# A change to a kernel

A Trainium2 kernel in raw Bass. Each change is traced through the code before it is run; then its result is given, and at the end why.

## The inputs

From the reference program:

~~~python
D_MODEL = 1024
BATCH = 1
SEQ = 1024
DEPTH = 1
N_FOX_HEADS = 8
FOX_HEAD_DIM = 64
FOX_WIDTH = N_FOX_HEADS * FOX_HEAD_DIM
N_DIFF_HEADS = 4
DIFF_QK_DIM = 64
DIFF_V_DIM = 2 * DIFF_QK_DIM
DIFF_QK_WIDTH = N_DIFF_HEADS * 2 * DIFF_QK_DIM
DIFF_WIDTH = N_DIFF_HEADS * DIFF_V_DIM
MIX_WIDTH = FOX_WIDTH + DIFF_WIDTH
IN_SIZES = (FOX_WIDTH, FOX_WIDTH, FOX_WIDTH, N_FOX_HEADS,
            DIFF_QK_WIDTH, DIFF_QK_WIDTH, DIFF_WIDTH)
IN_WIDTH = sum(IN_SIZES)
IN_SPLITS = tuple(int(v) for v in np.cumsum(IN_SIZES)[:-1])
ROPE_THETA = 500000.0
ROPE_DIM = DIFF_QK_DIM // 4
D_FF = 2816
FFN_RESIDUAL_WEIGHT = 0.5
Q_BLOCK = 128
RMS_EPS = 1e-6
DEPTH_2 = 2
CHUNK = 64
N_META = 16
EPS = 1e-6
N_EVEN = (DEPTH_2 + 1) // 2
N_ODD = DEPTH_2 // 2
CONV_W = 4
LRU_WIDTH = D_MODEL
LRU_BLOCKS = 4
LRU_BLOCK = LRU_WIDTH // LRU_BLOCKS
RG_LRU_C = 8.0
SSD_WIDTH = D_MODEL
SSD_HEAD_DIM = 64
SSD_HEADS = SSD_WIDTH // SSD_HEAD_DIM
SSD_GROUPS = 2
SSD_HPG = SSD_HEADS // SSD_GROUPS
def setup_inputs(seed=0):
    out = dict(first_inputs(seed))
    for name, value in second_inputs(seed + 1).items():
        if name != "x":
            out[name + "_2"] = value
    return out
def setup_inputs(seed=0):
    import zlib
    import numpy as np
    out = dict(_drawn_inputs(seed))
    spreads = {}
    factors = {'ffn1_post_g': 3.858,
     'mix_post_g': 3.456,
     'fox_forget_b': 8.0,
     'diff_lambda_q1': 8.0,
     'diff_subln_g': 4.391,
     'ffn2_pre_g': 5.502,
     'ffn2_post_g': 7.944,
     'lru_b_a_2': 8.0,
     'lru_b_x_2': 5.633,
     'ssd_d_2': 4.597,
     'ssd_norm_2': 2.852,
     'odd_norm_2': 3.24}
    for name, (base, spread) in spreads.items():
        noise = np.random.default_rng([zlib.crc32(name.encode()), seed]).standard_normal(out[name].shape)
        drawn = base * np.exp(spread * noise) if base else spread * noise
        out[name] = __import__('jax').numpy.asarray(drawn.astype(out[name].dtype))
    for name, factor in factors.items():
        out[name] = (out[name] * factor).astype(out[name].dtype)
    return out
~~~

## The kernel

This version passes the check below. Parts that the changes do not touch are left out, as marked.

~~~python
import itertools
import math
import concourse.bass as bass
from concourse import mybir
import numpy as np
D = 1024
T1 = 1024
META = 16
T2 = T1 + META
TK = 9 * 128
EPS = 1e-6
NEG = -1e30
# ... lines 13 to 319 left out
def pe_product(pe, out, K, part, key, wait=None):
# ... lines 321 to 894 left out
        pool_units(pool, UNIT_AT["E.8"])
        pool.wait_ge("pe_group", ("d", 2, 10, 7, 1))
        pool.wait_ge("dve_ffn", ("mul", 2, 21, 1))
        for ti in range(2):
            pool.x.memset(K.lxin[ti][:, 0:3], 0.0).then_inc(*pool.S.up("pool_lru", ("zero", ti)))
OUT_SUMS = [[(0, 0, k) for k in range(4)],
            [(0, 0, k) for k in range(4, 8)] + [(1, 0, 0)],
            [(1, 0, 1)],
            [(1, 0, 2), (0, 1, 0), (0, 1, 1)],
            [(1, 0, 3), (0, 1, 2), (0, 1, 3)],
            [(1, 0, 4), (0, 1, 4), (0, 1, 5)],
            [(1, 0, 5), (0, 1, 6)],
            [(1, 0, 6), (0, 1, 7)]]
OUT_ROWS = [[], [], [0, 1], [2, 3], [4, 5], [6], [7], []]
def pe_out_step(pe, norms, f):
    for c, st, k in OUT_SUMS[f]:
        pe_square(pe, norms[c], st, k)
def pe_out_end(pe, norms):
    pe_square(pe, norms[1], 0, 7)
def act_out_step(act, norms, f):
    for c, st, k in OUT_SUMS[f]:
        if st:
            act_high(act, norms[0], k)
        act_square(act, norms[c], st, k)
    if f == 1:
        act_root(act, norms[0], 0)
def act_out_end(act, norms):
    a, b = norms
    act_square(act, b, 0, 7)
    act_root(act, a, 1)
    act_root(act, b, 0)
    for k in range(8):
        act_high(act, b, k)
        act_square(act, b, 1, k)
    act_root(act, b, 1)
def dve_out_step(dve, norms, f):
    a = norms[0]
    if f == 2:
        dve_root(dve, a, 0)
    for k in OUT_ROWS[f]:
        dve_apply(dve, a, k)
    for k in OUT_ROWS[f - 1] if f else ():
        dve_low(dve, a, k)
    if f == 1:
        dve_variance(dve, a, 0)
def dve_out_end(dve, norms):
    a, b = norms
    dve_variance(dve, a, 1)
    dve_variance(dve, b, 0)
    dve_root(dve, a, 1)
    dve_root(dve, b, 0)
    for k in range(8):
        dve_apply(dve, b, k)
        if k:
            dve_low(dve, b, k - 1)
    dve_low(dve, b, 7)
    dve_scaled(dve, 2, 0, 0, norms)
    dve_variance(dve, b, 1)
    dve_root(dve, b, 1)
def exp_ln(act):
    act.x.preload_act_table_set("natural_log_exp_and_others")
def exp_ln(act):
    act.x.preload_act_table_set("natural_log_exp_and_others")
def _mixer_items():
    out = []
    for t in range(8):
        for c in range(2):
            for kb in range(4 * (c + 1)):
                out.append((len(out), t, c, kb))
    return out
MIX = _mixer_items()
LAST_Z = len(MIX) - 1
def chunk_end(t, c):
    return 12 * t + (3, 11)[c]
def is_end(it):
    return it[3] == 4 * it[2] + 3
def _mixer_places():
    out, prev = [], None
    ring = itertools.count()
    def banked(kind, arg):
# ... lines 975 to 981 stand in the diff
        if s in (5, 7) and t >= 4:
            return ("wide", "var")[s // 6], (t, 0)
        if s in (2, 4, 6, 8) and rope:
            return "rot", (t + 1, "kkqq"[s // 2 - 1], (s // 2 - 1) % 2)
# ... lines 986 to 1001 stand in the diff
            out.append(("begin", 8, 0))
        banked("z", it)
        tops = []
        if s < 3:
            tops = [(t, 5 + s, h) for h in range(2)]
        elif s >= 8 and t < 7:
# ... lines 1008 to 1014 stand in the diff
            out.append(("turn", (t + 1, 0), 0))
        if len(tops) > 1:
            banked("max", tops[1])
# ... lines 1018 to 1024 stand in the diff
                out.append(("total", prev[1:3], 0))
        if e and e[0] == "rot":
            out.append(("split", e[1], 0))
        if e and e[0] == "wide":
            out.append(("square", e[1], 0))
# ... lines 1030 to 1042 stand in the diff
    out.append(("total", prev[1:3], 0))
    out.append(("fill", 4, 0))
    banked("wide", (7, 1))
    out.append(("fill", 4, 0))
    out.append(("square", (7, 1), 0))
    banked("var", (7, 1))
    out.append(("fill", 4, 0))
    out.append(("root", (7, 1), 0))
    out.append(("part", (1, 4), 0))
    out.append(("restore", 1, 0))
    out.append(("fill", 1000, 0))
    return out
MIXER = _mixer_places()
MIX_PROJ = (("k", 1), ("q", 0), ("v", 2))
PARTS = ((0, 2), (2, 4), (4, 6), (6, 7), (7, 8))
PART_OF = (0, 0, 1, 1, 2, 2, 3, 4)
OUT_BANKS = (0, 1, 4, 5, 6, 7)
def mixer_unit(t, w):
    return f"IN.{(0 if t < 4 else 12) + 4 * w + t % 4}"
class Fill:
    def __init__(self):
        self.gen = None
    def work(self, n):
        for _ in range(n):
            if self.gen is not None and next(self.gen, "end") == "end":
                self.gen = None
# ... lines 1069 to 1075 stand in the diff
def two(K, b, x0, x1):
    return r3(K.ps[:, 512 * b:512 * b + 1024], 2)[:, :, x0:x1]
def z_geometry(it):
    n, t, c, kb = it
    return 128 * kb, max(0, 128 * kb - 512 * c)
def sum_tile(K, t, c):
    if c and t == 7:
        return K.mlast[:, :, :]
    return r3(K.ot[:, t + c, :], 2)
def out_bank(f):
    return OUT_BANKS[f % 6]
def pe_mixer(pe, norms, after):
    S, K = pe.S, pe.K
    PS = K.ps
    def gate(c):
        c0, c1 = HALVES[c]
        i, wh, wl = pe_unit(pe, "IN.24")
        pe.bank(c)
        pe_product(pe, K.bank(c), 8, eight1(K, wh, wl, c0, c1), ("gate", c), pe_paced(pe, norms[c], 1))
        pe_square(pe, norms[c], 1, 7)
        pe.banks[c] = [("dve_mix", ("z8", c))]
        S.freed[i] = "pe_group", ("gate", c)
    def project(t):
        for w, (which, u) in enumerate(MIX_PROJ):
            i, wh, wl = pe_unit(pe, mixer_unit(t, u))
            for c, (c0, c1) in enumerate(HALVES):
                b = prj_bank(t, w, c)
                pe.bank(b)
                part = eight1(K, wh, wl, c0, c1)
                for k in range(8):
                    a, b_, x, y = part(k)
                    pe.x.matmul(K.bank(b), a, x, start=k == 0, stop=False)
                    pe.x.matmul(K.bank(b), b_, x, start=False, stop=False)
                    last = pe.x.matmul(K.bank(b), a, y, start=False, stop=k == 7)
                    if k % 2 and k < 7:
                        yield
                last.then_inc(*S.up("pe_prj", (t, which, c)))
                pe.banks[b] = [("dve_prj", ("in", t, which, c))]
                if c:
                    S.freed[i] = "pe_prj", (t, which, 1)
                yield
    def rows():
        c0, c1 = HALVES[0]
        for f in range(8):
            i, wh, wl = pe_unit(pe, f"OUT.{f}")
            pe.bank(7)
            part = eight1(K, wh, wl, c0, c1)
            for k in range(8):
                a, b_, x, y = part(k)
                pe.wait_ge("pool_out", (0, PART_OF[k]))
                pe.x.matmul(K.bank(7), a, x, start=k == 0, stop=False)
                pe.x.matmul(K.bank(7), b_, x, start=False, stop=False)
                last = pe.x.matmul(K.bank(7), a, y, start=False, stop=k == 7)
                if k % 2 and k < 7:
                    yield
            last.then_inc(*S.up("pe_group", ("out", f, 0)))
            pe.banks[7] = [("dve_out", (f, 0))]
            S.freed[i] = "pe_group", ("out", f, 0)
            yield
    def top(t, qb, h, r, beside=None):
        b = 2 * r
        s0, s1 = 512 * h, min(128 * (qb + 1), 512 * h + 512)
        qh = q_tiles(K, t, qb // 4)[0]
        pe.bank(b)
        pe.bank(b + 1)
        pe.wait_ge(*low_ready(t, "q", qb // 4))
        pe.wait_ge(*low_ready(t, "k", h))
        for i in range(2):
            last = pe.x.matmul(PS[:, (b + i) * 512:(b + i) * 512 + s1 - s0],
                               qh[64 * i:64 * i + 64, 128 * (qb % 4):128 * (qb % 4) + 128],
                               K.mkh[t % 2][64 * i:64 * i + 64, s0:s1], start=True, stop=False, skip_group_check=True)
        if t < 4:
            pe.wait_ge("dve_mix", "ncr")
            for i in range(2):
                o = 64 * i + 2 * t + i
                last = pe.x.matmul(PS[:, (b + i) * 512:(b + i) * 512 + s1 - s0],
                                   K.mid[64 * i:64 * i + 64, o:o + 1].to_broadcast([64, 128]),
                                   K.mncr[64 * i:64 * i + 64, s0:s1], start=False, stop=False, skip_group_check=True)
        if h != qb // 4:
            last.then_inc(*S.up("pe_mix", ("max", t, qb, h)))
# ... lines 1156 to 1184 left out
            last = pe.x.matmul(PS[:, (b + i) * 512 + x0:(b + i) * 512 + 512], K.mones[64 * i:64 * i + 64, :],
                               K.mdg[c][64 * i:64 * i + 64, x0:512], start=False, stop=False, skip_group_check=True)
        if kb >= 4 * c:
            for i in range(2):
                last = pe.x.matmul(PS[:, (b + i) * 512 + x0:(b + i) * 512 + x0 + 128], K.cmb[:, :], K.idb[:, :],
                                   start=False, stop=False, skip_group_check=True)
        last.then_inc(*S.up("pe_mix", ("z", n)))
        pe.banks[b] = pe.banks[b + 1] = [("act_mix", ("p", n))]
    def turn(t, c):
        pe.bank(5)
        pe.wait_ge("dve_mix", ("max2", t, 7) if c else ("max", t, 3, 0))
        pe.x.matmul(PS[:, 2560:2688], K.mxt[c][:, :], K.m("ident")).then_inc(*S.up("pe_mix", ("turn", t, c)))
        pe.banks[5] = [("dve_mix", ("spread", t, c))]
    def mix(it):
        n, t, c, kb = it
        x0 = z_geometry(it)[1]
        p = K.mp[n % 2]
        if kb == 0:
            pe.bank(4)
            pe.bank(6)
        pe.wait_ge("act_mix", ("p", n))
        pe.wait_ge("act_prj", ("flip", t, kb // 4))
        last_one = is_end(it)
        for i in range(2):
            if t < 4:
                last = pe.x.matmul(PS[64 * i:64 * i + 64, 2048 + x0:2560], K.mvt[t % 2][:, kb, 64 * i:64 * i + 64],
                                   p[:, i, x0:512], start=kb == 0, stop=last_one, skip_group_check=True)
            else:
                b = 4 + 2 * i
                last = pe.x.matmul(PS[:, b * 512 + x0:b * 512 + 512], K.mvt[t % 2][:, kb, :], p[:, i, x0:512],
                                   start=kb == 0, stop=last_one, skip_group_check=True)
        last.then_inc(*S.up("pe_mix", ("mix", n)))
        if last_one:
            pe.banks[4] = [("dve_mix", ("o", t, c))]
            pe.banks[6] = [("dve_mix", ("o", t, c))]
    def total(t, c):
        pe.bank(5)
        pe.wait_ge("pool_mix", ("add", chunk_end(t, c)))
        for i in range(2):
            last = pe.x.matmul(PS[64 * i:64 * i + 64, 2560:3072], K.m("ones")[:, 0:64], sum_tile(K, t, c)[:, i, :])
        last.then_inc(*S.up("pe_mix", ("total", t, c)))
        pe.banks[5] = [("dve_mix", ("rec", t, c))]
    def flip(t, c, r):
        b = 2 * r
        pe.bank(b)
        pe.wait_ge("dve_prj", ("in", t, "v", c))
        for k in range(4):
            last = pe.x.transpose(PS[:, b * 512 + 128 * k:b * 512 + 128 * k + 128], K.mvr[:, 128 * k:128 * k + 128],
                                  K.m("ident"))
        last.then_inc(*S.up("pe_prj", ("flip", t, c)))
        pe.banks[b] = [("act_prj", ("flip", t, c))]
    def rot(t, which, c, r):
        pe.bank(2 * r)
        pe.wait_ge("dve_prj", ("in", t, which, c))
        pe.x.matmul(K.bank(2 * r), K.m("rot"), K.mx[:, :]).then_inc(*S.up("pe_prj", ("rot", t, which, c)))
        pe.banks[2 * r] = [("dve_prj", ("sin", t, which, c))]
    def wide(t, c, r):
        c0, c1 = HALVES[c]
        pe.bank(2 * r)
        pe.bank(2 * r + 1)
        pe.wait_ge("dve_mix", ("rec", t, c))
        for i in range(2):
            last = pe.x.matmul(K.bank(2 * r + i), K.m("ones")[64 * i:64 * i + 1, :], K.ot[64 * i:64 * i + 1, t, c0:c1])
        last.then_inc(*S.up("pe_mix", ("wide", t, c)))
        pe.banks[2 * r] = pe.banks[2 * r + 1] = [("act_mix", ("wide", t, c))]
    def var(t, c, r):
        pe.bank(2 * r)
        pe.wait_ge("act_mix", ("square", t, c))
        pe.x.matmul(K.bank(2 * r), K.m("ones"), K.mb[:, 0, :]).then_inc(*S.up("pe_mix", ("var", t, c)))
        pe.banks[2 * r] = [("dve_mix", ("var", t, c))]
    fill = Fill()
    fill.gen = project(0)
    gate(0)
    fill.work(4)
    gate(1)
    fill.work(12)
    for b in range(4):
        pe.bank(b)
    pe.wait_ge("dve_mix", "cum")
    for b in range(8):
# ... lines 1265 to 1271 stand in the diff
            fill.gen = project(arg) if arg < 8 else rows()
        elif what == "fill":
            fill.work(arg)
        elif what == "max":
            top(*arg, r, scores)
            scores = None
        elif what == "turn":
            turn(*arg)
        elif what == "z":
            z_rows(arg, r)
            if MIXER[at + 1][0] == "max":
                scores = arg, r
            else:
                z_rest(arg, r)
        elif what == "mix":
            mix(arg)
        elif what == "total":
            total(*arg)
        elif what == "flip":
            flip(*arg, r)
        elif what == "rot":
            rot(*arg, r)
        elif what == "wide":
            wide(*arg, r)
        elif what == "var":
            var(*arg, r)
    c0, c1 = HALVES[1]
    for f in range(8):
        i, wh, wl = pe_unit(pe, f"OUT.{f}'")
        b = out_bank(f)
        pe.bank(b)
        pe_product(pe, K.bank(b), 8, eight1(K, wh, wl, c0, c1), ("out", f, 1),
                   lambda k: pe.wait_ge("pool_out", (1, PART_OF[k])))
        pe.banks[b] = [("dve_out", (f, 1))]
        S.freed[i] = "pe_group", ("out", f, 1)
        pe_out_step(pe, after, f)
    pe_out_end(pe, after)
def act_mixer(act, norms, after):
    S, K = act.S, act.K
    PS = K.ps
    late_done(act, norms)
    def project(t):
        for w, (which, u) in enumerate(MIX_PROJ):
            act_units(act, UNIT_AT[mixer_unit(t, u)] + 1)
            for c, (c0, c1) in enumerate(HALVES):
                for k in range(3):
                    yield
                if t < 4 and which != "v":
                    hi_free(act, t, which, c)
                    act.wait_ge("dve_prj", ("in", t, which, c))
                    act.x.activation(hi_tile(K, t, which, c), K.mx[:, :],
                                     ACT.Copy).then_inc(*S.up("act_prj", ("hi", t, which, c)))
                if c:
                    act_units(act, UNIT_AT[mixer_unit(t, u)] + 2)
                yield
    def rows():
        for f in range(8):
            act_units(act, UNIT_AT[f"OUT.{f}"] + 1)
            for _ in range(4):
                yield
    def z(it, r):
        n, t, c, kb = it
        x0 = z_geometry(it)[1]
        p = K.mp[n % 2]
        act.wait_ge("pe_mix", ("z", n))
        if n >= 2:
            act.wait_ge("pe_mix", ("mix", n - 2))
            act.wait_ge("pool_mix", ("add", n - 1 if MIX[n - 2][3] == 0 else n - 2))
        else:
            act.wait_ge("dve_mix", "cum")
            act.wait_ge("dve_mix", "ct")
        if t < 4:
            for i in range(2):
                o = 64 + 8 * kb + 2 * t + i
                act.x.activation(p[:, i, x0:512], PS[:, (2 * r + i) * 512 + x0:(2 * r + i) * 512 + 512], ACT.Exp,
                                 bias=K.msm[:, o:o + 1]).then_inc(*S.up("act_mix", ("p", n) if i else ("p0", n)))
        else:
            act.x.activation(p[:, :, x0:512], two(K, 2 * r, x0, 512), ACT.Exp).then_inc(*S.up("act_mix", ("p", n)))
    def flip(t, c, r):
        act.wait_ge("pe_prj", ("flip", t, c))
        if t >= 2:
            act.wait_ge("pe_mix", ("mix", chunk_end(t - 2, 1)))
        act.x.activation(K.mvt[t % 2][:, 4 * c:4 * c + 4, :], r3(K.bank(2 * r), 4),
                         ACT.Copy).then_inc(*S.up("act_prj", ("flip", t, c)))
# ... lines 1356 to 1377 left out
    fill = Fill()
    fill.gen = project(0)
    fill.work(8)
# ... lines 1381 to 1385 left out
    fill.work(1000)
    for what, arg, r in MIXER:
        if what == "begin":
            fill.gen = project(arg) if arg < 8 else rows()
        elif what == "fill":
            fill.work(arg)
        elif what == "z":
            z(arg, r)
        elif what == "flip":
            flip(*arg, r)
# ... lines 1396 to 1420 left out
def dve_mixer(dve, norms, after):
# ... lines 1422 to 1438 left out
    def project(t):
        for w, (which, u) in enumerate(MIX_PROJ):
            for c in range(2):
# ... lines 1442 to 1446 left out
                if which == "v":
                    if t >= 4:
                        dve.wait_ge("dve_prj", ("rope", t, "q", 1))
                    if c or t:
                        dve.wait_ge("pe_prj", ("flip", t - 1 + c, 1 - c))
# ... lines 1452 to 1468 left out
    def top(t, qb, h, r):
# ... lines 1470 to 1476 left out
        elif t:
            dve.wait_ge("pe_mix", ("turn", t - 1, 0))
        dve.wait_ge("pe_mix", ("max", t, qb, h))
        dve.x.tensor_reduce(mx, two(K, 2 * r, 0, s1 - s0), AX.X, ALU.max).then_inc(*S.up("dve_mix", ("max", t, qb, h)))
        if h:
            if t:
                dve.wait_ge("pe_mix", ("turn", t - 1, 1))
            dve.wait_ge("dve_mix", ("max", t, qb, h))
            dve.x.tensor_tensor(own, mx, sm(8 + 4 * qb, 2), ALU.max).then_inc(*S.up("dve_mix", ("max2", t, qb)))
    def turn(t, c):
        if t:
            dve.wait_ge("pe_mix", ("z", chunk_end(t - 1, c)))
        dve.wait_ge("dve_mix", "select")
        dve.wait_ge("pe_mix", ("turn", t, c))
        dve.x.tensor_tensor(r3(K.mdg[c][:, :], 4), bh(PS[:, 2560:2688], 4), bc3(K.msel[:, :], 128),
                            ALU.mult).then_inc(*S.up("dve_mix", ("spread", t, c)))
    def total(t, c):
        c0, c1 = HALVES[c]
        o = K.ot[:, t, c0:c1]
        dve.wait_ge("pe_mix", ("total", t, c))
        dve.x.reciprocal(o, PS[:, 2560:3072]).then_inc(*S.up("dve_mix", ("rec", t, c)))
        if t < 4:
            dve.wait_ge("dve_mix", ("rec", t, c))
            dve.x.tensor_tensor(o, PS[:, 2048:2560], o, ALU.mult).then_inc(*S.up("dve_mix", ("o", t, c)))
    def rot(t, which, c, r):
        c0, c1 = HALVES[c]
        X, tmp = K.mx[:, :], K.mrot[:, :]
        dve.wait_ge("ld_rope", 0)
        if which == "k" and c == 0:
            dve.wait_ge("pe_prj", ("flip", t - 1, 1))
        dve.wait_ge("pe_prj", ("rot", t, which, c))
        dve.x.tensor_tensor(tmp, K.bank(2 * r), K.mcs[:, 1, c0:c1], ALU.mult).then_inc(*S.up("dve_prj", ("sin", t, which, c)))
        dve.wait_ge("dve_prj", ("sin", t, which, c))
        dve.wait_ge("pool_prj", ("cos", t, which, c))
        dve.x.tensor_tensor(X, X, tmp, ALU.add).then_inc(*S.up("dve_prj", ("rope", t, which, c)))
    def wide(t, c, r):
        c0, c1 = HALVES[c]
        o = K.ot[:, t, c0:c1]
        B0, B1 = K.mb[:, 0, :], K.mb[:, 1, :]
        dve.wait_ge("act_mix", ("wide", t, c))
        dve.x.tensor_tensor(o, PS[:, 2048:2560], B0, ALU.mult).then_inc(*S.up("dve_mix", ("first", t, c)))
        dve.x.scalar_tensor_tensor(B1, PS[:, 3072:3584], K.lams[:, 0:1], B1, ALU.mult,
                                   ALU.mult).then_inc(*S.up("dve_mix", ("o", t, c)))
        dve.wait_ge("dve_mix", ("o", t, c))
        dve.x.tensor_tensor(o, o, B1, ALU.add).then_inc(*S.up("dve_mix", ("sum", t, c)))
    def var(t, c, r):
        dve.wait_ge("pe_mix", ("var", t, c))
        dve.x.tensor_scalar(K.mb[:, 1, :], K.bank(2 * r), 1.0 / 128, EPS, ALU.mult,
                            ALU.add).then_inc(*S.up("dve_mix", ("var", t, c)))
    def root(t, c):
        c0, c1 = HALVES[c]
        o = K.ot[:, t, c0:c1]
        R, V = K.mb[:, 0, :], K.mb[:, 1, :]
        dve.wait_ge("act_mix", ("rs", t, c))
        dve.x.tensor_tensor(V, R, V, ALU.mult).then_inc(*S.up("dve_mix", ("r0", t, c)))
        dve.wait_ge("dve_mix", ("r0", t, c))
        dve.x.scalar_tensor_tensor(V, V, -0.5 * 0.8, R, ALU.mult, ALU.mult).then_inc(*S.up("dve_mix", ("r1", t, c)))
        dve.wait_ge("dve_mix", ("r1", t, c))
        dve.x.scalar_tensor_tensor(R, V, 1.5 * 0.8, R, ALU.add, ALU.mult).then_inc(*S.up("dve_mix", ("r2", t, c)))
        dve.wait_ge("dve_mix", ("r2", t, c))
        dve.x.scalar_tensor_tensor(o, o, K.v("diff_subln_g"), R, ALU.mult, ALU.mult).then_inc(*S.up("dve_mix", ("root", t, c)))
    fill = Fill()
    fill.gen = project(0)
    fill.work(8)
    dve.wait_ge("spill", ("mix", 1))
    dve.x.tensor_copy(K.mid[:, :], K.m("ident")).then_inc(*S.up("dve_mix", "ident"))
    dve.wait_ge("dve_mix", "z8")
    dve.x.tensor_scalar(e8, z8, 40.0, None, ALU.min).then_inc(*S.up("dve_mix", "min"))
    dve.wait_ge("act_mix", "ln")
    dve.x.tensor_tensor(z8, z8, e8, ALU.max).then_inc(*S.up("dve_mix", "sp"))
    dve.wait_ge("dve_mix", "sp")
    dve.x.memset(e8, 0.0).then_inc(*S.up("dve_mix", "zero"))
    dve.wait_ge("dve_mix", "zero")
    dve.x.tensor_tensor_scan(nc, z8, e8, 0.0, ALU.add, ALU.add).then_inc(*S.up("dve_mix", "cum"))
    dve.wait_ge("dve_mix", "cum")
    dve.x.tensor_copy(K.mncr[:, :], nc).then_inc(*S.up("dve_mix", "ncr"))
    fill.work(8)
    dve.wait_ge("pe_mix", "ct")
    dve.x.tensor_copy(CT, PS[:, 0:64]).then_inc(*S.up("dve_mix", "ct"))
    dve.wait_ge("dve_mix", "ncr")
    for c in range(2):
# ... lines 1558 to 1567 stand in the diff
            fill.work(arg)
        elif what == "max":
            top(*arg, r)
        elif what == "turn":
            turn(*arg)
        elif what == "total":
            total(*arg)
        elif what == "rot":
            rot(*arg, r)
        elif what == "wide":
            wide(*arg, r)
        elif what == "var":
            var(*arg, r)
        elif what == "root":
            root(*arg)
    c0, c1 = HALVES[1]
    for f in range(8):
        dve.wait_ge("pe_group", ("out", f, 1))
        dve.x.tensor_copy(K.acc[:, f, c0:c1], K.bank(out_bank(f))).then_inc(*S.up("dve_out", (f, 1)))
        dve_out_step(dve, after, f)
    dve_out_end(dve, after)
def pool_mixer(pool, A, norms):
    S, K = pool.S, pool.K
    pool.wait_ge("ld_meta", 0)
    for c, (c0, c1) in enumerate(((0, META + 512), (META + 512, T2))):
        pool.wait_ge("late_y", (norms[c].tag, 7))
        pool.x.dma_start(A["rs"][:, :, c0:c1], K.res[:, :, c0:c1]).then_inc(*S.up("spill", ("mix", c), 16))
    late_done(pool, norms)
    def project(t):
        for w, (which, u) in enumerate(MIX_PROJ):
            pool_units(pool, UNIT_AT[mixer_unit(t, u)] + 1)
            for c in range(2):
                for _ in range(3):
                    yield
                if t < 4 and which != "v":
                    split(t, which, c)
                if c:
                    pool_units(pool, UNIT_AT[mixer_unit(t, u)] + 2)
                yield
    def rows():
        for f in range(8):
            pool_units(pool, UNIT_AT[f"OUT.{f}"] + 1)
            for _ in range(4):
                yield
    def add(it):
        n, t, c, kb = it
        x0 = z_geometry(it)[1]
        total, p = sum_tile(K, t, c), K.mp[n % 2]
        if kb == 0:
            return
        pool.wait_ge("act_mix", ("p", n))
        if kb == 1:
            if c:
                pool.wait_ge("dve_mix", ("rec", t, 0))
                pool.wait_ge("pe_mix", ("z", chunk_end(t, 0)))
            elif t:
                pool.wait_ge("pe_mix", ("total", t - 1, 1))
            if x0:
                pool.x.tensor_copy(total[:, :, 0:x0], K.mp[(n - 1) % 2][:, :, 0:x0]).then_inc(*S.up("pool_mix", ("first", n)))
            pool.x.tensor_tensor(total[:, :, x0:512], K.mp[(n - 1) % 2][:, :, x0:512], p[:, :, x0:512],
                                 ALU.add).then_inc(*S.up("pool_mix", ("add", n)))
            return
        pool.wait_ge("pool_mix", ("add", n - 1))
        pool.x.tensor_tensor(total[:, :, x0:512], total[:, :, x0:512], p[:, :, x0:512],
                             ALU.add).then_inc(*S.up("pool_mix", ("add", n)))
    def rot(t, which, c):
        c0, c1 = HALVES[c]
        pool.wait_ge("ld_rope", 0)
        pool.wait_ge("pe_prj", ("rot", t, which, c))
        pool.x.tensor_tensor(K.mx[:, :], K.mx[:, :], K.mcs[:, 0, c0:c1],
                             ALU.mult).then_inc(*S.up("pool_prj", ("cos", t, which, c)))
    def split(t, which, c):
        pool.wait_ge("act_prj", ("hi", t, which, c))
        pool.x.tensor_tensor(lo_tile(K, t, which, c), K.mx[:, :], hi_tile(K, t, which, c),
                             ALU.subtract).then_inc(*S.up("pool_prj", ("lo", t, which, c)))
    def part(c, p):
        (c0, c1), (k0, k1) = HALVES[c], PARTS[p]
        pool.wait_ge("act_out", (c, p))
        pool.x.tensor_tensor(K.fxl[:, k0:k1, c0:c1], K.ot[:, k0:k1, c0:c1], K.fxh[:, k0:k1, c0:c1],
                             ALU.subtract).then_inc(*S.up("pool_out", (c, p)))
    def restore(late):
        if late:
            pool.wait_ge("dve_mix", ("root", 7, 1))
        else:
            pool.wait_ge("pe_mix", ("mix", chunk_end(6, 1)))
            pool.wait_ge("pe_prj", ("flip", 7, 1))
# ... lines 1654 to 1656 left out
    fill = Fill()
    fill.gen = project(0)
    pool.wait_ge("spill", ("mix", 1))
    pool.x.dma_start(K.mcs[:, :, :], A["rope"]).then_inc(*S.up("ld_rope", 0, 16))
    fill.work(1000)
    for what, arg, r in MIXER:
        if what == "begin":
            fill.gen = project(arg) if arg < 8 else rows()
        elif what == "fill":
            fill.work(arg)
# ... lines 1667 to 2094 left out
def pe_flip(pe, k, parts=range(3)):
# ... lines 2096 to 2099 left out
    for part in parts:
# ... lines 2101 to 2106 left out
        last.then_inc(*S.up("pe_ssd", ("flip", k, part)))
        pe.banks[b] = [("dve_ssd", ("flip", k, part))]
# ... lines 2109 to 2169 left out
def dve_flip(dve, k, parts=range(3)):
    S, K = dve.S, dve.K
    PS = K.ps
    for part in parts:
# ... lines 2174 to 2178 left out
        dve.wait_ge("pe_ssd", ("flip", k, part))
        dve.x.tensor_copy(o, i_).then_inc(*S.up("dve_ssd", ("flip", k, part)))
def dve_ssd_in(dve):
# ... lines 2182 to 2239 left out
    for k in range(12):
# ... lines 2241 to 2258 left out
        if k >= 2:
            if k - 2 < 8:
                dve.wait_ge("pe_ssd", ("flip", k - 2, 2))
# ... lines 2262 to 2322 left out
def scan_places(front, turn, back):
    prev = None
    for item in SCAN + [None]:
        if item:
            front(*item)
        if prev:
            back(*prev)
            if prev[0] and not prev[1]:
                turn(prev[0] - 1)
        prev = item
    turn(8)
def pe_scan(pe):
# ... lines 2335 to 2378 left out
    def back(c, g):
# ... lines 2380 to 2395 left out
        if c < 8:
            pe.bank(5)
            pe.wait_ge("pool_scan", ("xd", c, g))
            pe.wait_ge("dve_ssd", ("flip", 9, 2))
# ... lines 2400 to 2402 left out
    def turn(c):
# ... lines 2404 to 2406 left out
        for half in range(2):
# ... lines 2408 to 2412 left out
            last.then_inc(*S.up("pe_ssd", ("turn", c, half)))
            pe.banks[b] = [("act_ssd", ("turn", c, half))]
    scan_places(front, turn, back)
def act_scan(act):
# ... lines 2417 to 2448 left out
    def turn(c):
        t0, n = BLK[c]
        z_bank(act)
        act.wait_ge("dve_ssd", ("flip", 9, 2))
        for half in range(2):
            b = 6 + half
            src = r3(PS[:, b * 512:b * 512 + 512], 4)[:, :, 0:n]
            act.wait_ge("pe_ssd", ("turn", c, half))
            act.x.activation(K.res[:, 4 * half:4 * half + 4, t0:t0 + n], src,
                             ACT.Copy).then_inc(*S.up("act_ssd", ("turn", c, half)))
# ... lines 2459 to 2468 left out
    scan_places(front, turn, back)
def dve_scan(dve):
# ... lines 2471 to 2496 left out
    def values(c, g):
# ... lines 2498 to 2501 left out
        if c >= 2:
            dve.wait_ge("pe_ssd", ("turn", c - 2, 1))
# ... lines 2504 to 2580 left out
def scan_end(e):
    e.wait_ge("pe_ssd", ("turn", 8, 1))
    e.wait_ge("act_ssd", ("turn", 8, 1))
# ... lines 2584 to 2629 left out
        part = eight(K, wh, wl, c0, c1)
# ... lines 2631 to 2859 left out
def _odd_places():
    out, pipe = [], [None] * 5
    def step(it, lo_unit):
# ... lines 2863 to 2867 left out
        if it is not None:
            out.append(("z", it))
            if it[1] < 7 and it[0] % PER_T in (12, 14, 16):
                out.append(("turn", (it[1] + 1, it[0] % PER_T // 2 - 6)))
# ... lines 2872 to 2926 left out
def pe_odd(pe):
# ... lines 2928 to 2961 left out
    def turn(t, part):
# ... lines 2963 to 3010 left out
    def running(it, mat, part, first=False):
# ... lines 3012 to 3046 left out
    fill = Fill()
    fill.gen = project(0)
    fill.work(1000)
    for part in range(3):
        turn(0, part)
    for what, arg in ODD_PLACES:
        if what == "begin":
            fill.gen = project(arg) if arg < 8 else rows()
        elif what == "fill":
            fill.work(arg)
        elif what == "z":
            z(arg)
        elif what == "turn":
            turn(*arg)
# ... lines 3061 to 3066 left out
def act_odd(act):
# ... lines 3068 to 3141 left out
    fill = Fill()
    fill.gen = project(0)
    fill.work(1000)
    for what, arg in ODD_PLACES:
        if what == "begin":
            fill.gen = project(arg) if arg < 8 else rows()
        elif what == "fill":
            fill.work(arg)
# ... lines 3150 to 3159 left out
def dve_odd(dve):
# ... lines 3161 to 3181 left out
    def turn(t, part):
# ... lines 3183 to 3233 left out
    fill = Fill()
    fill.gen = project(0)
    fill.work(1000)
    for part in range(3):
        turn(0, part)
    for what, arg in ODD_PLACES:
        if what == "begin":
            fill.gen = project(arg) if arg < 8 else rows()
        elif what == "fill":
            fill.work(arg)
        elif what == "z":
            z(arg)
        elif what == "turn":
            turn(*arg)
# ... lines 3248 to 3255 left out
def pool_odd(pool, A):
# ... lines 3257 to 3299 left out
    fill = Fill()
    fill.gen = project(0)
# ... lines 3302 to 3305 left out
    fill.work(1000)
    for what, arg in ODD_PLACES:
        if what == "begin":
            fill.gen = None if arg < 8 else rows()
        elif what == "fill":
            fill.work(arg)
# ... lines 3312 to 3357 left out
    for what, arg in LAST:
# ... lines 3359 to 3384 left out
    for what, arg in LAST:
# ... lines 3386 to 3409 left out
    for what, arg in LAST:
# ... lines 3411 to 3426 left out
    for what, arg in LAST:
# ... lines 3428 to 3659 left out
~~~

## The check

Each version is built for the chip and then run in the instruction-level simulator with its race detector on. The run must end, and the outputs must be finite and agree with the reference within bounds. A version can fail by a data race, a semaphore race, a deadlock, NaN or inf, wrong values, a read of memory that it has not written, or a refusal by the build. The simulator fills memory that was never written with NaN and refuses most reads of bytes that still belong to an earlier tile.

## Change 1, to the kernel above

~~~diff
--- before.py
+++ after.py
@@ -975,7 +975,7 @@
         out.append((kind, arg, next(ring) % 2))
     def extra(t, s):
         rope = 4 <= t + 1 < 8
-        if s == 0:
+        if s == (4 if t == 7 else 0):
             return "flip", (t, 1)
         if s in (1, 3) and t - 1 >= 4:
             return ("wide", "var")[s // 2], (t - 1, 1)
@@ -986,16 +986,22 @@
         if s == 10 and t < 7:
             return "flip", (t + 1, 0)
         return None
-    for j in range(4):
+    for j in range(0, 4, 2):
         banked("max", (0, j, 0))
+        banked("max", (0, j + 1, 0))
+        out.append(("fill", 2, 0))
     for h in range(2):
         banked("max", (0, 4, h))
+    out.append(("turn", (0, 0), 0))
     banked("flip", (0, 0))
-    out.append(("turn", (0, 0), 0))
+    out.append(("fill", 4, 0))
     for it in MIX:
         n, t, c, kb = it
         s = n % 12
         work = 1 if t < 7 else 2
+        later = t == 6 and s >= 10
+        if t == 7 and s < 4:
+            work = 1
         if s == 0 and t < 7:
             out.append(("begin", t + 1, 0))
         if t == 7 and s == 8:
@@ -1008,7 +1014,8 @@
             tops = [(t + 1, s - 8, 0)] + ([(t + 1, 4, s - 10)] if s >= 10 else [])
         if tops:
             banked("max", tops[0])
-        out.append(("fill", work, 0))
+        if not later or s == 11:
+            out.append(("fill", work, 0))
         if s == 3:
             out.append(("turn", (t, 1), 0))
         if s == 11 and t < 7:
@@ -1018,7 +1025,8 @@
         e = extra(t, s)
         if e:
             banked(*e)
-        out.append(("fill", work, 0))
+        if not later and (t < 7 or s >= 4):
+            out.append(("fill", work, 0))
         if prev:
             out.append(("mix", prev, 0))
             if is_end(prev):
@@ -1030,13 +1038,13 @@
         if e and e[0] == "var":
             out.append(("root", e[1], 0))
         if t == 7:
-            if s < 4:
-                out.append(("part", (0, s), 0))
+            if 3 <= s < 7:
+                out.append(("part", (0, s - 3), 0))
             elif s == 7:
                 out.append(("part", (0, 4), 0))
             elif s >= 8:
                 out.append(("part", (1, s - 8), 0))
-            if s == 1:
+            if s == 5:
                 out.append(("restore", 0, 0))
         prev = it
     out.append(("mix", prev, 0))
@@ -1069,7 +1077,9 @@
 def low_ready(t, which, c):
     return "pool_prj", ("lo", t, which, c)
 def prj_bank(t, w, c):
-    return 7 if t else 4 + (2 * w + c) % 4
+    if t:
+        return 7
+    return 6 if (w, c) == (2, 1) else 4 + (2 * w + c) % 4
 def q_tiles(K, t, c):
     i = 0 if c == 0 else 1 + t % 2
     return K.mqh[i], K.mql[i]
@@ -1265,7 +1275,6 @@
         last = pe.x.matmul(PS[:, 8 * b:8 * b + 8], K.mnc[0:8, 128 * b:128 * b + 128], K.mat[0:8, 0:8])
     last.then_inc(*S.up("pe_mix", "ct"))
     pe.banks[0] = [("dve_mix", "ct")]
-    fill.work(1000)
     scores = None
     for at, (what, arg, r) in enumerate(MIXER):
         if what == "begin":
@@ -1558,10 +1567,7 @@
         dve.x.memset(K.mxt[c][:, :], 0.0).then_inc(*S.up("dve_mix", ("none", c)))
     dve.x.tensor_tensor(K.msel[:, :], K.m("ident")[:, 0:4], K.m("ident")[:, 64:68],
                         ALU.add).then_inc(*S.up("dve_mix", "select"))
-    fill.work(4)
     for what, arg, r in MIXER:
-        if (what, arg) == ("flip", (0, 0)):
-            fill.work(4)
         if what == "begin":
             fill.gen = project(arg) if arg < 8 else rows()
         elif what == "fill":
~~~

### Trace

1. Hunks in order.
 - `extra`: for t == 7 the `flip (7, 1)` moves from s=0 to s=4, so the `ring` parity (banks 0/1 or 2/3) shifts there.
 - Opening: `fill 2` after each pair of maxes, `turn (0, 0)` ahead of `flip (0, 0)`, `fill 4` after it.
 - Loop: t=7, s<4 takes `work = 1`; `later` marks t=6, s 10 and 11.
 - First fill dropped at t=6 s=10. Second fill dropped at t=6 s=10, 11 and t=7 s<4.
 - `part (0, 0..3)` moves from s 0..3 to s 3..6; `restore 0` from s=1 to s=5.
 - `prj_bank`: for t=0, w=2, c=1, bank 5 becomes bank 6.
 - PE loses `fill.work(1000)` before the places. DVE loses `fill.work(4)` before them and the other four at `flip (0, 0)`.

2. Fill counts for project(0). PE's generator yields after k=1, 3, 5 and after each group's increment: 4 per (w, c), 24 in all. PE runs 4 + 12 = 16 before the places, which is k0, k1, q0, q1. The places add 2 + 2 + 4 = 8, total 24, and the last `then_inc` precedes the 24th yield. DVE runs 8 + 8, then the same 8. Its yield lines are partly left out; the old 8 + 8 + 4 + 4 = 24 fits 4 per group. `begin 1` therefore cuts nothing off on PE, and DVE agrees under that count.

3. Does the interleaving make a cycle at the start? PE order: top0, top1, half of v0, top2, top3, rest of v0, top(4,0), top(4,1), turn(0,0), flip(0,0), v1. DVE order: max0, max1, fill 2, max2, max3, fill 2 (copy v0), max(4,0), max(4,1), turn, fill 4 (copy v1). The v1 copy has `dve.wait_ge("pe_prj", ("flip", t - 1 + c, 1 - c))`, which is flip (0,0); PE issues that flip before v1. The flip waits for `("in", 0, "v", 0)`, which DVE makes in its second fill 2. Even if DVE's v0 wait came at the first of its four trips, top2 and top3 need only max0 and max1, and PE can reach v0. No cycle.

4. ACT still runs `fill.work(1000)` before its places, whereas PE now keeps v0 and v1 for later. Could ACT stall on a weight slot that only PE's v1 frees (`pe_prj (0, v, 1)`)? The body of `act_units` is left out, so take that strictest case. PE reaches v1 through tops (pool's `lo` for k and q, which come earlier in the ACT and Pool generators), `ncr`, DVE maxes and the DVE v0 copy. The flip's bank 2r has r=0 (seventh banked item); its prior user is max(0,4,0), freed by DVE. None of these needs ACT past its q work and the v weights. The ACT copy of flip is needed by a later user of r=0 and by `mix`, both after v1 has been issued. The stall resolves.

5. Banks 4 to 7 at the start. k0, k1, q0, q1 take 4, 5, 6, 7. v0 takes 4 behind `("in", 0, "k", 0)`. turn(0,0) takes 5 behind `("in", 0, "k", 1)`. v1 takes 6 behind `("in", 0, "q", 0)`. The first `mix` calls `pe.bank(4)` and `pe.bank(6)`, so it waits for both v copies. Had v1 stayed on 5, it would have followed turn and waited for spread. The DVE line that picks the bank to read is left out; `prj_bank` is the visible name for it. No printed line reads bank 5 for v1.

6. turn(0,0) itself: PE waits `("max", 0, 3, 0)`, issued by DVE ahead of its turn. DVE turn waits `select`, made before the places. `mxt[0]` columns for qb 0..3 are then complete; the maxes for qb 4 belong to c=1. Ordered.

7. project(7). It begins at t=6 s=0. s=0..9 give 20 trips; s=10 none; s=11 one (21); t=7 s=0..3 give 22, 23, 24, 25. Trip 20 ends v0, at s=9's second fill, so `flip (7, 0)` at s=10 has its source `in (7, v, 0)`. DVE's v0 copy waits `rope (7, q, 1)`, whose rot stands at s=8, earlier in DVE's own queue. v1 ends on trip 24, t=7 s=2, and its DVE copy waits flip(7,0), already issued. `flip (7, 1)` at s=4 follows. If it had stayed at s=0, PE would have met a wait for a copy that needs its own later matmuls; the move is required and present. `begin 8` at s=8 finds the generator spent.

8. At t=7, kb=4 is s=8, and its mix is placed at s=9. ACT's flip at s=4 waits mix chunk_end(5,1), long past. It closes.

9. Does `extra` collide? At t=7 s=4: s is not in (1, 3) or (5, 7), and `rope = 4 <= 8 < 8` is false, so the slot was empty. At s=0 it now returns None. `wide (6, 1)` at s=1 and `var` at s=3 remain. With the ring shifted, each user still calls `pe.bank(2 * r)` and the consumers read r from the same list. The pair z(s=1), wide(6,1): wide takes z(s=0)'s pair behind `("p", n)`, which ACT issues first. Ordered.

10. t=6 s=10: z, max(7,2,0), max(7,4,0) now follow without a fill. `scores` passes to the first max and becomes None; the second max takes z's banks behind ACT's `p`. top(7,4,0) wants q half 1, from the rot at s=8. No break.

11. Parts. `rows` and `project` both use `eight1(K, wh, wl, ...)`, while `part` writes `K.fxl[:, k0:k1, c0:c1]`; could part(0, .) overwrite project(7)'s operand? project(7) reads half 0 only through trip 20; v1 on half 1 ends at s=2. part(0,0) is now at s=3, after all of it in every list. Its ACT wait is left out, but even a wait for `pe_prj (7, v, 1)` can be met. part(0,4) stays at s=7 and the rows start at s=8 with `pool_out (0, PART_OF[k])`, so all five come first. part(1, .) starts at s=8, past v1.

12. restore(0) at s=5: Pool waits `("flip", 7, 1)`, issued by PE at s=4, and mix chunk_end(6,1). PE's s=4 flip needs only DVE work from s=2 and a bank that ACT frees, not Pool's s=5 work. At the old s=1 Pool would have been held while later adds waited; the move avoids it. The restore is later than before, so no storage is reused earlier.

13. Forecast. The counts match the new places on the engines whose generators are printed, and the waits form no cycle. The riskiest access is v1 of project(0) in bank 6, closed by `pe.banks[6]` from q0 and by `pe.bank(6)` in the first mix; next is flip(7,1), closed by trip 24 at s=2. What remains is in the omitted lines of the DVE project and weight units. A pass is expected.

Verdict before the run: it passes the check (chance of passing: 85 in 100).

### Result

The version passed the check.

## Why change 1 passed

A near version deadlocked:

~~~text
DeadlockException: Deadlock detected!
simulate(): machine quiescent with 47 timeline(s) still parked — deadlock:
  core 0 I-23608: parked on SemWait { wait: SyncWait { sync_type: semaphore, id: 116, ant_name: Some("dve_prj"), wait_mode: sem_ge_imm, wait_value: Some(74), wait_reg: None }, receive_overhead_ns: 8 }
  core 0 I-28861: parked on SemWait { wait: SyncWait { sync_type: semaphore, id: 112, ant_name: Some("pe_prj"), wait_mode: sem_ge_imm, wait_value: Some(73), wait_reg: None }, receive_overhead_ns: 7 }
[cut]
~~~

From that version to this one:

~~~diff
--- before.py
+++ after.py
@@ -1000,5 +1000,5 @@
         s = n % 12
         work = 1 if t < 7 else 2
-        later = t == 6 and 4 <= s < 8
+        later = t == 6 and s >= 10
         if t == 7 and s < 4:
             work = 1
@@ -1015,5 +1015,6 @@
         if tops:
             banked("max", tops[0])
-        out.append(("fill", work, 0))
+        if not later or s == 11:
+            out.append(("fill", work, 0))
         if s == 3:
             out.append(("turn", (t, 1), 0))
@@ -1038,11 +1039,11 @@
             out.append(("root", e[1], 0))
         if t == 7:
-            if s < 4:
-                out.append(("part", (0, s), 0))
+            if 3 <= s < 7:
+                out.append(("part", (0, s - 3), 0))
             elif s == 7:
                 out.append(("part", (0, 4), 0))
             elif s >= 8:
                 out.append(("part", (1, s - 8), 0))
-            if s == 1:
+            if s == 5:
                 out.append(("restore", 0, 0))
         prev = it
~~~

The tightest places are the rotations and flips of t = 7. Each needs a finished group of `project(7)`, whose remaining matmuls sit behind it on PE. The rule comes from the code: `rot` waits `("dve_prj", ("in", t, which, c))`, DVE's copy needs PE's last matmul of that group, and a group takes 4 fill trips.

Here `later = t == 6 and s >= 10` keeps two trips per step through s=9. So q0 ends on trip 12 at s=5, before its rot at s=6. Trip 16 (q1) falls at s=7, before the rot at s=8. Trip 20 (v0) falls at s=9, before `flip (7, 0)` at s=10.

The near version used `4 <= s < 8`, which drops the second fill of those steps. Trips before the rot at s=6 are then 8 + 1 + 1 + 1 = 11, one short of q0. PE's rot waits for DVE's copy, that copy stands behind DVE's own rot, and DVE's rot waits for PE's rot.

The message fits: counting printed `pe_prj` increments gives 68 before t = 7, then k0, rot, k1, rot, and, with q0 one trip short, the rot of q0, so that rot is 73, the parked value. The parked `dve_prj` 74 is q0's `rope`, not its copy: one `in` per group, as PE's waits name it, plus the printed `sin` and `rope` gives 66 before `project(7)`, then `in`, `sin`, `rope` for k0 and for k1 give 72, and DVE's rot of q0, ahead of q0's `in`, gives 73 and 74.

On a chip. No chip run of this version is shown, and a pass in the simulator leaves that open.

The trace in hindsight. The forecast was right. Step 7 decided it by counting fill trips, but it tested only the flips; the rot deadlines for q0 at s=6 and q1 at s=8, the first of which stopped the near version, were not counted.

Step 9 is false in "wide takes z(s=0)'s pair behind `("p", n)`": at s=1 the ring gives z, max(7,6,0), max(7,6,1), wide, so wide takes max(7,6,0)'s pair. Step 12 is false in "a bank that ACT frees": s=3 and s=4 put z, var(6,1), z, flip on the ring, so flip (7,1) takes the bank of var(6,1), which `pe.banks` leaves to DVE's `("var", t, c)`.

The pass settles in the simulator the doubts in steps 2, 4, 5 and 11, which rested on left-out lines of DVE's `project`, `act_units`, the bank DVE reads for v1, and ACT's wait before the parts.

To carry over. When fill trips are moved or dropped in such an interleaved list, count for every consumer (each rot and flip, and each max and z) the trips issued before it on the same queue, since being one trip short makes PE and DVE wait on each other.
